# A change to a kernel

A Trainium2 kernel in raw Bass. Each change is traced through the code before it is run; then its result is given, and at the end why.

## The inputs

From the reference program:

~~~python
D_MODEL = 1024
BATCH = 1
SEQ = 512
DEPTH = 2
DEC_BATCH = 8
DEC_SEQ = 8
PAST_LEN = 2048
PAGE_SIZE = 128
N_A = DEPTH // 2
N_B = DEPTH - N_A
MEM_W = D_MODEL // 4
H_MEM = 4
MEM_HD = MEM_W // H_MEM
N_MEM = 256
RET_HD = 128
H_RET = (D_MODEL - MEM_W) // RET_HD
RET_W = H_RET * RET_HD
RET_CHUNK = 128
V_HD = 128
H_MLA = (D_MODEL - MEM_W) // V_HD
MLA_W = H_MLA * V_HD
Q_LORA = 384
KV_LORA = 256
NOPE = 128
ROPE = 64
Q_BLOCK = 128
D_FF = 4 * D_MODEL
ROPE_BASE = 10000.0
EPS = 1e-6
kernel_name = 'yoco_retention_mla_memory_decoder_step'
F32 = jnp.float32
~~~

The reference program's inputs, by name, type and shape:

~~~text
x_prompt: float32 [1, 512, 1024]
x_sample: float32 [8, 8, 1024]
mem_prompt: float32 [1, 256, 1024]
state_ret: float32 [1, 8, 6, 128, 128]
cache_mla: float32 [160, 128, 320]
cache_mem_k: float32 [2, 8, 256, 4, 64]
cache_mem_v: float32 [2, 8, 256, 4, 64]
page_table: int32 [8, 16]
a_norm1: float32 [1, 1024]
a_w_in: float32 [1, 1024, 3328]
a_w_out: float32 [1, 1024, 1024]
b_norm1: float32 [1, 1024]
b_w_in: float32 [1, 1024, 640]
b_q_norm: float32 [1, 384]
b_w_qb: float32 [1, 384, 1152]
b_w_out: float32 [1, 1024, 1024]
kv_norm: float32 [1024]
w_dkv: float32 [1024, 320]
kv_a_norm: float32 [256]
w_uk: float32 [6, 256, 128]
w_uv: float32 [6, 256, 128]
mem_norm: float32 [2, 1024]
w_mem_k: float32 [2, 1024, 256]
w_mem_v: float32 [2, 1024, 256]
mlp_norm: float32 [2, 1024]
w_up: float32 [2, 1024, 4096]
w_down: float32 [2, 4096, 1024]
final_norm: float32 [1024]
~~~

## The kernel

This version passes the check below. Parts that the changes do not touch are left out, as marked.

~~~python
from contextlib import ExitStack
import numpy as np
import concourse.bass as bass
from concourse import mybir
F32 = mybir.dt.float32
F32R = mybir.dt.float32r
I32 = mybir.dt.int32
ALU = mybir.AluOpType
ACT = mybir.ActivationFunctionType
AX = mybir.AxisListType.X
P = 128
D = 1024
KD = D // P
SEQ, NB, TS = 512, 8, 8
NS = NB * TS
ROWS = SEQ + NS
HALF = ROWS // 2
RT = SEQ // P
DEPTH = 2
H_MEM, MEM_HD, NMEM, MEM_W = 4, 64, 256, 256
H_RET, RET_W = 6, 768
H_MLA, Q_LORA, KV, NOPE, ROPE = 6, 384, 256, 128, 64
# ... lines 23 to 32 left out
MEM_UNITS = 2 * RT
UNITS = MEM_UNITS + RT * H_MLA
# ... lines 35 to 38 left out
SLOT = [0] + [(1, 2, 3, 0, 4)[(n - 1) % 5] for n in range(1, CHUNKS)]
# ... lines 40 to 42 left out
CHUNK = 512
# ... lines 44 to 64 left out
A_XH = A_RES + ACTS
A_XL = A_XH + ACTS
A_MH = A_XL + ACTS
A_ML = A_MH + ACTS
# ... lines 69 to 71 left out
A_KT = A_WL + NSPLIT * KD * P * 4
A_MROW = A_KT + DEPTH * 2 * NMEM * 4
A_IDENT = A_MROW + DEPTH * 2 * 512 * 4
# ... lines 75 to 77 left out
A_RSTD = A_VEC + 256
A_SS = A_RSTD + TILE
A_SQ = A_SS + TILE
A_T1 = A_SQ + TILE
A_T2 = A_T1 + TILE
# ... lines 83 to 88 stand in the diff
class Count:
    def __init__(self, sem):
        self.sem, self.n, self.lap, self.i, self.at = sem, 0, 0, None, 0
    def enter(self, i, lap):
        self.i, self.lap, self.at = i, lap, self.n
# ... lines 94 to 96 left out
    def value(self):
        return self.n if self.i is None else self.i * self.lap + self.n
def at(pos, i, lap=LAP):
    return pos if i is None else i * lap + pos
def halves(ap):
    return ap.rearrange("p (a b) -> p a b", a=2)
def build(nc, t, o):
    with ExitStack() as ctx:
# ... lines 105 to 108 left out
        def sem(name):
            return ctx.enter_context(nc.semaphore(name))
# ... lines 111 to 113 left out
        mh = sb("mh", [P, KD, ROWS], F32R, A_MH)
        ml = sb("ml", [P, KD, ROWS], F32R, A_ML)
# ... lines 116 to 118 left out
        kT = sb("kT", [P, DEPTH, 2, NMEM], F32, A_KT)
        mrow = sb("mrow", [P, DEPTH, 2, 2 * MEM_W], F32, A_MROW)
        ident = sb("ident", [P, P], F32, A_IDENT)
# ... lines 122 to 128 left out
        qm = sb("qm", [P, 2, ROWS], F32, A_QM)
# ... lines 130 to 184 left out
        mem = []
        for layer in range(DEPTH):
            tk = area((A_XH, b0)[layer])
            m = {}
            if layer == 0:
                m = dict(E=sb("memE0", [P, 2, NMEM], F32, A_SS),
                         PT=sb("memPT0", [P, 2, 2 * P], F32, A_SS + 2048))
# ... lines 192 to 209 left out
        CH = 8 * CKR * 4
# ... lines 211 to 213 left out
        mE = sb("mE", [P, 2, CHUNK], F32, A_XH + 2 * CH)
        mPT = sb("mPT", [P, 2, CHUNK], F32, A_RSTD)
# ... lines 216 to 224 left out
        ps = ctx.enter_context(nc.psum_tensor("ps", [P, 8, 512], F32))
# ... lines 226 to 237 left out
        h_hi, h_lo = sem("h_hi"), sem("h_lo")
        ss_ps, std_ready = sem("ss_ps"), sem("std_ready")
        mem_hi, mem_lo = sem("mem_hi"), sem("mem_lo")
        kv_rows_ps, kv_rows = sem("kv_rows_ps"), sem("kv_rows")
        out_dma, y_out = sem("out_dma"), sem("y_out")
        gate_tanh = sem("gate_tanh")
        me_sc, me_max, me_exp, me_norm = sem("me_sc"), sem("me_max"), sem("me_exp"), sem("me_norm")
        me_tr, me_pt, me_pv, me_hi, me_lo = sem("me_tr"), sem("me_pt"), sem("me_pv"), sem("me_hi"), sem("me_lo")
        ms_kc = [sem(f"ms_kc{n}") for n in range(4)]
        ms_vc = [sem(f"ms_vc{n}") for n in range(4)]
        ms_q, ms_tr, ms_kT = sem("ms_q"), sem("ms_tr"), sem("ms_kT")
        ms_sc, ms_max, ms_exp, ms_ptr, ms_pt, ms_pv, ms_o, ms_otr, ms_hi, ms_lo = (
            sem(f"ms_{n}") for n in ("sc", "max", "exp", "ptr", "pt", "pv", "o", "otr", "hi", "lo"))
        s0_in = sem("s0_in")
        s_out = sem("s_out")
        r_rows, r_act, r_dve, r_sc, r_masked, r_kv, r_st, r_up, r_state, r_o = (
            sem(f"r_{n}") for n in ("rows", "act", "dve", "sc", "masked", "kv", "st", "up", "state", "o"))
        r_var, r_std, r_norm, r_back, r_mix, r_hi, r_lo = (
            sem(f"r_{n}") for n in ("var", "std", "norm", "back", "mix", "hi", "lo"))
        b_in, uk_in, uk_tr, uk_T = sem("b_in"), sem("uk_in"), sem("uk_tr"), sem("uk_T")
        c_done = sem("c_done")
        c_tr, c_row = sem("c_tr"), sem("c_row")
        qa_hi, qa_lo, qr_ready = sem("qa_hi"), sem("qa_lo"), sem("qr_ready")
        kv_ps, kv_act, kv_dve = sem("kv_ps"), sem("kv_act"), sem("kv_dve")
        ab_ps, l_q = sem("ab_ps"), sem("l_q")
        u_sc, u_max, u_exp, u_norm, u_tr, u_pt, u_pv, u_hi, u_lo = (
            sem(f"u_{n}") for n in ("sc", "max", "exp", "norm", "tr", "pt", "pv", "hi", "lo"))
        pg_in = [[sem(f"pg_in{n}_{bb}") for bb in range(2)] for n in range(5)]
        uv_in, uvs_in, table_in = sem("uv_in"), sem("uvs_in"), sem("table_in")
        l_tr, l_keys_act, l_keys_dve, l_new, l_probs, l_back, l_sc, l_max, l_exp, l_alpha, l_pv, l_o, l_fin = (
            sem(f"l_{n}") for n in ("tr", "keys_act", "keys_dve", "new", "probs", "back", "sc", "max", "exp", "alpha", "pv", "o", "fin"))
        uv_ps, uv_hi, uv_lo = sem("uv_ps"), sem("uv_hi"), sem("uv_lo")
# ... lines 270 to 289 left out
        def t_done(what):
            kind, n, u = what
# ... lines 292 to 299 stand in the diff
        def _(sp):
            def load(m, src, i=None, k=KD):
                if m >= NRAW or i is not None:
                    sp.wait_ge(wlo_ready, at(m - NRAW + 1, i))
                sp.dma_start(raw[:, m % NRAW, 0:k, :], src).then_inc(w_loaded[m % NRAW], 16)
            sp.dma_start(ident[:, :], t["c_ident"]).then_inc(mem_in, 16)
# ... lines 306 to 314 left out
            for h in range(H_RET):
# ... lines 316 to 360 left out
            for n in range(1, CHUNKS):
# ... lines 362 to 364 left out
                elif SLOT[n] == 4:
                    sp.wait_ge(out_dma, 16 * (2 * DEPTH + 2))
                    sp.wait_ge(u_sc, MEM_UNITS)
# ... lines 368 to 385 left out
        def _(pool):
# ... lines 387 to 432 left out
            pool.wait_ge(s_out, 32 * H_RET)
            pool.wait_ge(r_lo, H_RET)
# ... lines 435 to 446 left out
        def _(pe):
            mm = pe.matmul
            def dense(m, hi, lo, n=HALF, i=None, ready=None, k=None, part=None, half=None, final=None):
# ... lines 450 to 465 left out
                if final in part:
                    last.then_inc(left_ready if half == 0 else acc_ready, 1)
# ... lines 468 to 475 left out
            for n in range(4 + KD + 1):
# ... lines 477 to 489 left out
                else:
                    for kk in range(KD):
                        last = pe.transpose(ps[:, b, NS * kk:NS * kk + NS], xsrow[:, P * kk:P * kk + P], ident[0:NS, 0:NS])
# ... lines 493 to 496 left out
            mm(ps[:, 4, 0:NMEM], ones[:, :], ss[:, 0:NMEM], start=True, stop=True).then_inc(ss_ps, 1)
            for layer in range(DEPTH):
                for j in range(4):
                    dense(M_MEM + 4 * layer + j, lambda kk, col, n: mh[:, kk, NMEM * layer:NMEM * layer + n],
                          lambda kk, col, n: ml[:, kk, NMEM * layer:NMEM * layer + n], n=NMEM,
                          ready=(mem_lo, lambda kk: 8 * layer + kk + 1))
            def kv_to_rows(m):
                if m >= 2:
                    pe.wait_ge(kv_rows, m - 1)
                src = kT[:, m // 4, m % 2, :] if m % 4 < 2 else vT[:, 2 * (m // 4) + m % 2, :]
                for r in range(2):
                    last = pe.transpose(ps[:, 6 + m % 2, P * r:P * r + P], src[:, P * r:P * r + P], ident[:, :])
                last.then_inc(kv_rows_ps, 1)
            stats(2 * KD)
            for j in range(2):
                dense(M_Z + j, tiles(xh), tiles(xl), ready=(x_lo, lambda kk: kk + 1) if j == 0 else None)
# ... lines 513 to 538 stand in the diff
                pe.wait_ge(ms_kc[b % 4], 16 * (2 * layer + b // 4 + 1))
                if b >= 2:
                    pe.wait_ge(ms_kT, NB * layer + b - 1)
# ... lines 542 to 546 left out
                for j in range(2):
                    for r in range(2):
                        last = pe.transpose(ps[:, 4 + b % 2, 256 * j + P * r:256 * j + P * r + P],
                                            kc[:, b % 4, r, P * j:P * j + P], ident[:, :])
                last.then_inc(ms_tr, 1)
            def sample_scores(layer, g):
                G, mb = 2 * layer + g, mem[layer]
                pe.wait_ge(ms_kT, NB * layer + 4 * g + 4)
                pe.wait_ge(*((ms_exp, G) if g else (ms_q, layer + 1)))
                for j in range(2):
                    for bq in range(4):
                        last = mm(ps[32 * bq:32 * bq + 32, 6, 0:NMEM], mb["qblk"][:, j, 4 * g + bq, :], mb["kcT"][bq][:, j, :],
# ... lines 559 to 584 left out
            def ret_rows(h):
# ... lines 586 to 594 left out
                mm(ps[0:NS, 6, 256:256 + NS], zk[:, SEQ:ROWS], zq[:, SEQ:ROWS], start=True, stop=True).then_inc(r_rows, 1)
# ... lines 596 to 601 left out
            def ret_kv(h):
# ... lines 603 to 607 left out
                for half in range(2):
                    rows = slice(32 * half, 32 * half + 32)
                    mm(ps[rows, 6, 0:P], aTs[:, rows], vrs[:, :], start=True, stop=False)
                for b in range(NB // 2):
                    for half in range(2):
                        rows = slice(32 * half, 32 * half + 32)
                        last = mm(ps[rows, 6, 0:P], qexp[:, 4 * half + b, :], s0[:, 4 * half + b, :], start=False, stop=(b == NB // 2 - 1))
                last.then_inc(r_kv, 1)
            def ret_update(h):
                pe.wait_ge(r_masked, h + 1)
                pe.wait_ge(r_st, h + 1)
                for half in range(2):
                    rows = slice(32 * half, 32 * half + 32)
                    last = mm(ps[:, 4 + half, :], krs[rows, :], vexp[rows, :, :].rearrange("p b e -> p (b e)"), start=True, stop=True)
                last.then_inc(r_up, 1)
            def ret_out(h):
                pe.wait_ge(r_state, h + 1)
                for n in range(RT):
                    last = mm(ps[:, 4, P * n:P * n + P], aT[:, n, :], vrow[:, n, :], start=True, stop=(n == 0))
                    if n:
                        last = mm(ps[:, 4, P * n:P * n + P], qd[:, P * n:P * n + P], st[:, n - 1, :], start=False, stop=True)
                last.then_inc(r_o, 1)
            def ret_back(h):
                pe.wait_ge(r_norm, h + 1)
                for n in range(RT):
                    pe.transpose(ps[:, 5, P * n:P * n + P], onorm[:, n, :], ident[:, :])
                pe.transpose(ps[:, 6, 0:NS], onorm[0:NS, RT, :], ident[0:NS, 0:NS]).then_inc(r_back, 1)
            def z_tile(h, part, middle=None):
                for ks in (range(KD // 2), range(KD // 2, KD)):
                    dense(M_Z + 2 + 4 * h + part, tiles(xh), tiles(xl), part=ks)
                    if middle and 0 in ks:
                        middle(h - 1)
            def first_turn(h):
                sample_turn(0, 1)
            sample_keys(0, 0)
            sample_keys(0, 1)
            z_tile(0, 0)
            sample_keys(0, 2)
            sample_keys(0, 3)
            sample_scores(0, 0)
            z_tile(0, 1)
# ... lines 649 to 654 left out
            z_tile(0, 2)
            sample_scores(0, 1)
            sample_back(0, 0)
            z_tile(0, 3, first_turn)
            sample_values(0, 1)
            for h in range(1, H_RET):
                for part in range(4):
                    u = unit_of(h, part)
# ... lines 663 to 672 stand in the diff
                        unit_values_a(u)
            def out_part(j, *part):
                dense(M_OUT[0] + j, tiles(mh), tiles(ml), part=part, final=H_RET - 1)
            last = H_RET - 1
            ret_rows(last)
            pe.wait_ge(me_lo, MEM_UNITS)
# ... lines 679 to 689 left out
            pe.wait_ge(r_lo, H_RET)
# ... lines 691 to 757 left out
            def turn(n):
# ... lines 759 to 764 left out
                if n <= RT:
                    rows = P if n < RT else NS
                    for c in range(2):
                        pe.transpose(ps[0:rows, bank, P * c:P * c + P], cT[:, c, P * n:P * n + rows], ident[:, :])
                    pe.transpose(ps[0:rows, bank, 2 * P:2 * P + 64], krz[0:64, 0, P * n:P * n + rows], ident[0:64, 0:64]).then_inc(c_tr, 1)
# ... lines 770 to 779 left out
            def key_or_value(e):
                if e >= 4:
                    pe.wait_ge((kv_act, kv_dve)[e % 2], (e - 4) // 2 + 1)
                for c in range(2):
                    if e < H_MLA:
                        last = mm(ps[:, e % 4, 0:SEQ], uk[:, c, e, :], cT[:, c, 0:SEQ], start=(c == 0), stop=(c == 1))
                    else:
                        r, half = (e - H_MLA) // 2, (e - H_MLA) % 2
                        last = mm(ps[:, e % 4, 0:3 * P], cT[:, c, P * r:P * r + P],
                                  uv[:, c, 3 * half:3 * half + 3, :].rearrange("p h v -> p (h v)"), start=(c == 0), stop=(c == 1))
# ... lines 790 to 795 left out
            for c in range(2):
                for h in range(H_MLA):
                    last = mm(ps[:, 6 + c, NS * h:NS * h + NS], ukT[:, h, P * c:P * c + P], qn[:, h, SEQ:ROWS], start=True, stop=True)
            last.then_inc(ab_ps, 1)
            pe.wait_ge(kv_act, ITEMS // 2)
            pe.wait_ge(kv_dve, ITEMS // 2)
            def unit_scores(q):
                if not 0 <= q < UNITS:
                    return
# ... lines 805 to 813 stand in the diff
                    keys = P * (i + 1)
                    mm(ps[:, q % 2, 0:keys], qn[:, h, P * i:P * i + P], kn[:, h, 0:keys], start=True, stop=False)
                    last = mm(ps[:, q % 2, 0:keys], qr[:, h // 2, P * i:P * i + P], krz[:, h % 2, 0:keys], start=False, stop=True)
                last.then_inc(u_sc, 1)
            def unit_turn(q):
                if not 0 <= q < UNITS:
                    return
                pe.wait_ge(u_norm, q + 1)
                if q:
# ... lines 823 to 831 stand in the diff
                last.then_inc(u_tr, 1)
            def unit_values(q):
# ... lines 834 to 848 stand in the diff
                        last = mm(ps[:, 3, 0:P], vrowB[:, j, P * h:P * h + P], mPT[:, q % 2, P * j:P * j + P], start=(j == 0), stop=(j == i))
                last.then_inc(u_pv, 1)
            def turned(kind, n, u=0):
# ... lines 852 to 857 left out
                if kind == "keys":
                    if u in (0, 2):
                        pe.wait_ge(pg_in[SLOT[n]][u // 2], 64 * SLOT[:n + 1].count(SLOT[n]))
                    for g in range(4):
                        bb, k, two = (4 * u + g) // 10, (4 * u + g) % 10 // 2, g % 2
                        rows = pages[SLOT[n]][bb][:, 2 * two:2 * two + 2, :].rearrange("p g n -> p (g n)")
                        last = pe.transpose(ps[:, bank, P * g:P * g + P], rows[:, P * k:P * k + P], ident[:, :])
                elif kind == "probs":
                    s = chunk_step(n)
                    pe.wait_ge(l_exp, s + 1)
                    for g in range(4):
                        last = pe.transpose(ps[:, bank, P * g:P * g + P], sE[:, s % 2, P * g:P * g + P], ident[:, :])
# ... lines 870 to 916 left out
            def page_values(n):
# ... lines 918 to 922 left out
                for g in range(4):
                    for bb in range(2):
                        last = mm(ps[64 * bb:64 * bb + 64, 7, 0:KV], sPT[:, s % 2, g, 64 * bb:64 * bb + 64], pages[SLOT[n]][bb][:, g, 0:KV],
                                  start=(g == 0), stop=(g == 3))
                last.then_inc(l_pv, 1)
            for n in range(-1, CHUNKS + 2):
# ... lines 929 to 932 left out
                page_values(n - 2)
                unit_values(2 * (n - 1))
                if n % 4 == 1:
                    turned("new", n // 4)
                unit_turn(2 * (n - 1) + 1)
                turned("keys", n, 3)
                unit_scores(2 * n + 1)
                new_scores(n)
                new_values(n - 1)
                turned("keys", n, 4)
                unit_scores(2 * (n + 1))
                if n % 4 == 2 and n > 2:
                    turned("back", n // 4 - 1)
# ... lines 946 to 952 stand in the diff
            dense(M_OUT[1] + 1, tiles(mh), tiles(ml), half=0)
            pe.wait_ge(uvs_in, 32)
            pe.wait_ge(l_back, PAIRS)
            pe.wait_ge(l_exp, 5 * PAIRS)
            for h in range(H_MLA):
                for c in range(2):
                    last = mm(ps[:, 6, NS * h:NS * h + NS], uvs[:, c, h, :], ols[:, c, h, :], start=(c == 0), stop=(c == 1))
            last.then_inc(uv_ps, 1)
            out_and_mlp(1)
            for first, stop in ((0, 2), (2, RT + 1)):
# ... lines 963 to 965 left out
                for r in range(first, stop):
                    rows = P if r < RT else NS
                    last = mm(ps[0:rows, 7, 64 * r:64 * r + 64], ss[:, P * r:P * r + rows], ones[:, 0:64], start=True, stop=True)
# ... lines 969 to 971 left out
                for n in range(2 * first, 2 * stop):
                    r, g = n // 2, n % 2
                    rows = P if r < RT else NS
# ... lines 975 to 980 left out
        def _(act):
            own = Count(act_own)
            def do(ins, count=own):
                ins.then_inc(count.sem, 1)
                count.n += 1
                act.wait_ge(count.sem, count.value())
# ... lines 987 to 1018 left out
            for kk in range(KD):
                head(mh[:, kk, NMEM:2 * NMEM], memT[:, kk, :], G_MEM + KD + kk, C[mem_hi])
# ... lines 1021 to 1026 left out
            for j in range(2):
                w_head(M_Z + j + 1)
                for m in range(4 * j, 4 * j + 4):
                    act.wait_ge(kv_rows_ps, m + 1)
                    col = MEM_W * (m % 4 // 2) + P * (m % 2)
                    do(f(mrow[:, m // 4, :, col:col + P], ps[:, 6 + m % 2, 0:2 * P].rearrange("p (r d) -> p r d", r=2), ACT.Copy), C[kv_rows])
            def unit_exp_a(u):
                act.wait_ge(me_max, u + 1)
                for b in range(2):
                    do(f(mem[0]["E"][:, b, :], ps[:, 7, 256 * b:256 * b + 256], ACT.Exp,
                         bias=vec[:, 4 + b:5 + b], scale=MEM_SCALE, accum_out=vec[:, 8 + b:9 + b]), C[me_exp] if b else own)
            def unit_turn_a(u):
# ... lines 1039 to 1047 stand in the diff
                    act.wait_ge(ms_sc, 2 * layer + 1)
                do(f(mem[layer]["kcT"][b % 4][:, :, :], ps[:, 4 + b % 2, :].rearrange("p (j m) -> p j m", j=2), ACT.Copy), C[ms_kT])
            def sample_exp(layer, g):
                G, mb = 2 * layer + g, mem[layer]
# ... lines 1052 to 1054 left out
            def sample_turn(layer, g):
                act.wait_ge(ms_ptr, 2 * layer + g + 1)
                do(f(mem[layer]["PTS"][:, :, :], ps[:, 7, 0:256].rearrange("p (r c) -> p r c", r=2), ACT.Copy), C[ms_pt])
            def sample_heads(layer, g):
                act.wait_ge(ms_otr, 2 * layer + g + 1)
                for a in range(2):
                    for j in range(2):
                        src = ps[64 * a:64 * a + 64, 7, P * j:P * j + P].rearrange("p (b h t) -> p b h t", b=4, h=H_MEM)[:, :, 2 * j + a, :]
                        dst = mh[64 * a:64 * a + 64, 6 + j, SEQ + 32 * g:SEQ + 32 * g + 32].rearrange("p (b t) -> p b t", b=4)
                        do(f(dst, src, ACT.Copy), C[ms_hi])
            def ret_rows(h):
                act.wait_ge(r_rows, h + 1)
                do(f(krow[:, :, :], ps[:, 4, :].rearrange("p (n d) -> p n d", n=RT), ACT.Copy, scale=kdec[:, h:h + 1]), C[r_act])
# ... lines 1068 to 1074 left out
            def z_tile(h, part, middle=None):
                m = M_Z + 2 + 4 * h + part
                w_head(m + 1)
                if middle:
                    middle(h - 1)
                if part == 3:
                    act.wait_ge(acc_free, m + 1)
                    do(f(t2[:, :], t1[:, :], ACT.Tanh, scale=0.5), C[gate_tanh])
# ... lines 1083 to 1086 left out
            z_tile(0, 0)
            sample_keys(0, 2)
            sample_keys(0, 3)
            z_tile(0, 1)
# ... lines 1091 to 1096 left out
            z_tile(0, 2)
            sample_heads(0, 0)
            sample_exp(0, 1)
            z_tile(0, 3, first_turn)
            for h in range(1, H_RET):
                for part in range(4):
                    u = unit_of(h, part)
# ... lines 1104 to 1113 stand in the diff
                    if u is not None and part % 2:
                        unit_values_a(u)
            last = H_RET - 1
# ... lines 1117 to 1120 left out
            def out_and_mlp(layer, g_next):
# ... lines 1122 to 1130 left out
                def group(base, i=None):
                    last = i is None
# ... lines 1133 to 1213 left out
            for e in range(0, ITEMS, 2):
# ... lines 1215 to 1217 left out
                else:
                    r, half = (e - H_MLA) // 2, (e - H_MLA) % 2
                    do(f(vrowB[:, r, 3 * P * half:3 * P * half + 3 * P], ps[:, e % 4, 0:3 * P], ACT.Copy), C[kv_act])
            def unit_exp(q):
                if not 0 <= q < UNITS:
                    return
                act.wait_ge(u_max, q + 1)
                if q >= 2:
                    act.wait_ge(u_tr, q - 1)
                v = 16 * (q % 2)
                if q < MEM_UNITS:
                    for b in range(2):
                        do(f(mE[:, q % 2, 256 * b:256 * b + 256], ps[:, q % 2, 256 * b:256 * b + 256], ACT.Exp,
                             bias=vec[:, v + 4 + b:v + 5 + b], scale=MEM_SCALE, accum_out=vec[:, v + 8 + b:v + 9 + b]),
                           C[u_exp] if b else own)
                else:
                    keys = P * ((q - MEM_UNITS) // H_MLA + 1)
                    do(f(mE[:, q % 2, 0:keys], ps[:, q % 2, 0:keys], ACT.Exp, bias=vec[:, v + 4:v + 5], scale=MLA_SCALE,
                         accum_out=vec[:, v + 8:v + 9]), C[u_exp])
            def unit_turn(q):
                if not 0 <= q < UNITS:
                    return
                act.wait_ge(u_tr, q + 1)
                if q >= 2:
                    act.wait_ge(u_pv, q - 1)
# ... lines 1243 to 1257 stand in the diff
                x = t_at["keys", n, u]
                act.wait_ge(l_tr, x + 1)
                if n >= 2:
                    act.wait_ge(l_sc, chunk_step(n - 2) + 1)
                do(f(cTs[n % 2][:, 4 * u:4 * u + 4, :], ps[:, 4 + x % 2, :].rearrange("p (g k) -> p g k", g=4), ACT.Copy), C[l_keys_act])
            def new_probs(n):
# ... lines 1264 to 1269 left out
                do(f(sPT[0:NEW, s % 2, 0, :], ps[0:NEW, 4 + x % 2, 0:P], ACT.Copy), C[l_new])
# ... lines 1271 to 1306 left out
            for first, stop in ((0, 2), (2, RT + 1)):
# ... lines 1308 to 1313 left out
                for r in range(first, stop):
                    rows = P if r < RT else NS
# ... lines 1316 to 1318 left out
                    act.dma_start(dst, yrow[r][0:rows, 512:D]).then_inc(y_out_act, 16)
        @block.vector
        def _(dve):
            own = Count(dve_own)
            def do(ins, count=own):
                ins.then_inc(count.sem, 1)
                count.n += 1
                dve.wait_ge(count.sem, count.value())
# ... lines 1327 to 1330 left out
            tt, stt, ts, copy = dve.tensor_tensor, dve.scalar_tensor_tensor, dve.tensor_scalar, dve.tensor_copy
# ... lines 1332 to 1384 left out
            do(tt(ropeC[:, :], ropeC[:, :], rstd[:, :], ALU.mult))
            do(tt(ropeS[:, :], ropeS[:, :], rstd[:, :], ALU.mult))
            for j in range(2):
                w_tail(M_Z + j + 1)
                scaled(M_Z + j, qm[:, j, :], rstd[:, :])
            def mem_queries(layer):
                qb = mem[layer]["qblk"]
                for a in range(2):
                    for j in range(2):
                        h = 2 * j + a
                        do(copy(qb[64 * a:64 * a + 64, j, :, TS * h:TS * h + TS],
                                qm[64 * a:64 * a + 64, j, SEQ:ROWS].rearrange("p (b t) -> p b t", t=TS)),
                           C[ms_q] if a and j else own)
            def unit_max_a(u):
                dve.wait_ge(me_sc, u + 1)
                do(dve.reduce_max(vec[:, 0:2], ps[:, 7, :].rearrange("p (b m) -> p b m", b=2), AX))
                do(ts(vec[:, 4:6], vec[:, 0:2], -MEM_SCALE, None, ALU.mult), C[me_max])
            def unit_norm_a(u):
                dve.wait_ge(me_exp, u + 1)
                do(dve.reciprocal(vec[:, 12:14], vec[:, 8:10]))
# ... lines 1405 to 1414 stand in the diff
                do(ts(vec[:, 33:34], vec[:, 32:33], -MEM_SCALE, None, ALU.mult), C[ms_max])
            def sample_sum(layer, g):
                dve.wait_ge(ms_exp, 2 * layer + g + 1)
                do(dve.reciprocal(vec[:, 35:36], vec[:, 34:35]))
            def sample_norm(layer, g):
                dve.wait_ge(ms_pv, 2 * layer + g + 1)
                do(ts(mem[layer]["OS"][:, :], ps[:, 7, 256:256 + MEM_W], vec[:, 35:36], None, ALU.mult), C[ms_o])
            def sample_low(layer, g):
                dve.wait_ge(ms_hi, 4 * (2 * layer + g + 1))
                for a in range(2):
                    for j in range(2):
                        src = ps[64 * a:64 * a + 64, 7, P * j:P * j + P].rearrange("p (b h t) -> p b h t", b=4, h=H_MEM)[:, :, 2 * j + a, :]
                        sl = (slice(64 * a, 64 * a + 64), 6 + j, slice(SEQ + 32 * g, SEQ + 32 * g + 32))
                        do(tt(ml[sl].rearrange("p (b t) -> p b t", b=4), src,
                              mh[sl].bitcast(F32).rearrange("p (b t) -> p b t", b=4), ALU.subtract),
                           C[ms_lo] if a and j else own)
            def ret_rows(h):
                zq = z[:, h % 2, 0, :]
                dve.wait_ge(r_rows, h + 1)
                do(ts(krs[:, :], ps[0:NS, 6, 0:P], kdec[0:NS, H_RET + h:H_RET + h + 1], None, ALU.mult))
# ... lines 1435 to 1461 left out
            def ret_out(h):
                def rows(n):
# ... lines 1464 to 1484 left out
            def z_tile(h, part, middle=None, end=None):
                m = M_Z + 2 + 4 * h + part
                w_tail(m + 1)
                if middle:
                    middle(h - 1)
                dst = z[:, h % 2, part, :]
                if part < 2:
                    dve.wait_ge(acc_ready, m + 1)
                    do(tt(halves(t1[:, :]), acc(m), halves(ropeC[:, :]), ALU.mult))
                    for a, b in ((0, 64), (64, 0)):
                        do(tt(halves(t2[a:a + 64, :]), acc(m)[b:b + 64], halves(ropeS[b:b + 64, :]), ALU.mult), C[acc_free] if a else own)
                    do(tt(dst, t1[:, :], t2[:, :], ALU.add))
                elif part == 2:
                    scaled(m, dst, rstd[:, :])
                else:
                    scaled(m, t1[:, :], rstd[:, :])
                if end:
                    end(h - 1)
                if part == 3:
                    dve.wait_ge(gate_tanh, h + 1)
                    do(stt(dst, t2[:, :], 1.0, t1[:, :], ALU.add, ALU.mult))
            do(dve.memset(gn[:, :], 1.0))
            do(dve.memset(mem[0]["qblk"][:, :, :, :], 0.0))
            mem_queries(0)
            z_tile(0, 0)
            sample_max(0, 0)
            sample_sum(0, 0)
            z_tile(0, 1)
            sample_norm(0, 0)
            z_tile(0, 2)
# ... lines 1515 to 1517 left out
            z_tile(0, 3)
            sample_norm(0, 1)
            for h in range(1, H_RET):
                for part in range(4):
                    u = unit_of(h, part)
# ... lines 1523 to 1536 stand in the diff
            for step in (ret_rows, ret_scores, ret_kv, ret_update, ret_out, ret_back):
                step(last)
            def add_residual(m, j, i=None):
                dve.wait_ge(acc_ready, at(m + 1, i))
                do(tt(halves(res[:, j, :]), halves(res[:, j, :]), acc(m), ALU.add), C[acc_free])
            def out_and_mlp(layer, g_next):
# ... lines 1543 to 1552 left out
                def group(base, i=None):
                    last = i is None
# ... lines 1555 to 1653 left out
            for k in range(ITEMS):
                if k <= RT:
                    rows = P if k < RT else NS
# ... lines 1657 to 1661 left out
                if k % 2:
# ... lines 1663 to 1665 left out
                    else:
                        r, half = (k - H_MLA) // 2, (k - H_MLA) % 2
# ... lines 1668 to 1674 left out
            def latent_queries(half, which, c, count=own):
                rows, src = (slice(0, P), slice(0, P)) if half is None else (slice(64 * half[0], 64 * half[0] + 64), slice(64 * half[1], 64 * half[1] + 64))
# ... lines 1677 to 1687 left out
            def unit_max(q):
# ... lines 1689 to 1691 left out
                dve.wait_ge(u_sc, q + 1)
                if q < MEM_UNITS:
                    do(dve.reduce_max(vec[:, v:v + 2], ps[:, q % 2, :].rearrange("p (b m) -> p b m", b=2), AX))
                    do(ts(vec[:, v + 4:v + 6], vec[:, v:v + 2], -MEM_SCALE, None, ALU.mult), C[u_max])
                else:
                    i = (q - MEM_UNITS) // H_MLA
                    last = ps[:, q % 2, P * i:P * i + P]
                    do(tt(last, last, diag[:, :], ALU.add))
                    do(dve.reduce_max(vec[:, v:v + 1], ps[:, q % 2, 0:P * (i + 1)], AX))
                    do(ts(vec[:, v + 4:v + 5], vec[:, v:v + 1], -MLA_SCALE, None, ALU.mult), C[u_max])
            def unit_norm(q):
                if not 0 <= q < UNITS:
                    return
                v = 16 * (q % 2)
                dve.wait_ge(u_exp, q + 1)
                if q < MEM_UNITS:
                    do(dve.reciprocal(vec[:, v + 12:v + 14], vec[:, v + 8:v + 10]))
                    E = mE[:, q % 2, :].rearrange("p (b m) -> p b m", b=2)
                    do(tt(E, E, vec[:, v + 12:v + 14].unsqueeze(2).to_broadcast([P, 2, NMEM]), ALU.mult), C[u_norm])
                else:
                    do(dve.reciprocal(vec[:, v + 12:v + 13], vec[:, v + 8:v + 9]))
# ... lines 1713 to 1728 stand in the diff
                x = t_at["keys", n, u]
                dve.wait_ge(l_tr, x + 1)
                if n >= 2:
# ... lines 1732 to 1741 left out
            def back(n):
                x = t_at["back", n, 0]
                dve.wait_ge(l_tr, x + 1)
                dve.wait_ge(u_pv, MEM_UNITS)
# ... lines 1746 to 1806 left out
            for first, stop in ((0, 2), (2, RT + 1)):
# ... lines 1808 to 1812 left out
                for r in range(first, stop):
                    rows = P if r < RT else NS
# ... lines 1815 to 1833 left out
    same = (r[:, None] // TS == r[None, :] // TS) & (r[None, :] >= r[:, None])
# ... lines 1835 to 1843 left out
    row = np.arange(P)
# ... lines 1845 to 1870 left out
~~~

## The check

Each version is built for the chip and then run in the instruction-level simulator with its race detector on. The run must end, and the outputs must be finite and agree with the reference within bounds. A version can fail by a data race, a semaphore race, a deadlock, NaN or inf, wrong values, a read of memory that it has not written, or a refusal by the build. The simulator fills memory that was never written with NaN and refuses most reads of bytes that still belong to an earlier tile.

## Change 1, to the kernel above

~~~diff
--- before.py
+++ after.py
@@ -83,6 +83,10 @@
 A_QM = A_T2 + TILE
 A_FREE = A_QM + 2 * TILE
 SB_END = 229344
+def unit_place(q):
+    if q < MEM_UNITS:
+        return q // 2, H_RET + q % 2
+    return (q - MEM_UNITS) // H_MLA, (q - MEM_UNITS) % H_MLA
 def unit_of(h, part):
     t = 4 * (h - 1) + part - 2
     return t // 2 if 0 <= t < 2 * MEM_UNITS else None
@@ -292,8 +296,6 @@
             if kind == "keys":
                 return (l_keys_dve, n + 1) if u == 3 else (l_keys_act, 4 * n + min(u, 3) + 1)
             return {"new": l_new, "probs": l_probs, "back": l_back}[kind], n + 1
-        def evicted(q):
-            return (q + 1) // 2 if q < MEM_UNITS else MEM_UNITS // 2 + q - MEM_UNITS + 1
         def wcols(w, col, k=KD):
             return w[0:k * P, col:col + P].rearrange("(k p) n -> p k n", p=P)
         @block.sync
@@ -513,26 +515,25 @@
                 for m in range(4 * j, 4 * j + 4):
                     kv_to_rows(m)
             def unit_scores_a(u):
-                i, a = u // 2, u % 2
+                i, b = u // 2, u % 2
                 pe.wait_ge(*((me_lo, u) if u else (ms_lo, 2)))
-                for b in range(2):
-                    last = mm(ps[:, 7, 256 * b:256 * b + 256], qm[64 * a:64 * a + 64, b, P * i:P * i + P],
+                for a in range(2):
+                    last = mm(ps[:, 7, 256 * a:256 * a + 256], qm[64 * a:64 * a + 64, b, P * i:P * i + P],
                               kT[64 * a:64 * a + 64, 0, b, :], start=True, stop=True)
                 last.then_inc(me_sc, 1)
             def unit_turn_a(u):
                 pe.wait_ge(me_norm, u + 1)
                 for r in range(2):
-                    for b in range(2):
-                        last = pe.transpose(ps[:, 7, P * (2 * r + b):P * (2 * r + b) + P], mem[0]["E"][:, b, P * r:P * r + P], ident[:, :])
+                    for a in range(2):
+                        last = pe.transpose(ps[:, 7, P * (2 * r + a):P * (2 * r + a) + P], mem[0]["E"][:, a, P * r:P * r + P], ident[:, :])
                 last.then_inc(me_tr, 1)
             def unit_values_a(u):
-                a = u % 2
                 pe.wait_ge(me_pt, u + 1)
-                for b in range(2):
-                    h = a + 2 * b
-                    for r in range(2):
-                        last = mm(ps[64 * a:64 * a + 64, 7, P * b:P * b + P], mrow[:, 0, r, MEM_W + 64 * h:MEM_W + 64 * h + 64],
-                                  mem[0]["PT"][:, r, P * b:P * b + P], start=(r == 0), stop=(r == 1))
+                for r in range(2):
+                    for a in range(2):
+                        h = a + 2 * (u % 2)
+                        last = mm(ps[64 * a:64 * a + 64, 7, 0:P], mrow[:, 0, r, MEM_W + 64 * h:MEM_W + 64 * h + 64],
+                                  mem[0]["PT"][:, r, P * a:P * a + P], start=(r == 0), stop=(r == 1))
                 last.then_inc(me_pv, 1)
             def sample_keys(layer, b):
                 kc = mem[layer]["kc"]
@@ -663,10 +664,10 @@
                     def middle(h):
                         if h == 0 and part == 0:
                             sample_back(0, 1)
+                        if u is not None:
+                            (unit_scores_a, unit_turn_a)[part % 2](u)
                         if part < 2:
                             (ret_rows, ret_kv)[part](h)
-                        if u is not None:
-                            (unit_scores_a, unit_turn_a)[part % 2](u)
                     z_tile(h, part, middle)
                     (ret_scores, ret_update, ret_out, ret_back)[part](h - 1)
                     if u is not None and part % 2:
@@ -805,9 +806,9 @@
                 if q >= 2:
                     pe.wait_ge(u_exp, q - 1)
                 if q < MEM_UNITS:
-                    i, a = q // 2, q % 2
-                    for b in range(2):
-                        last = mm(ps[:, q % 2, 256 * b:256 * b + 256], qm[64 * a:64 * a + 64, b, P * i:P * i + P],
+                    i, b = q // 2, q % 2
+                    for a in range(2):
+                        last = mm(ps[:, q % 2, 256 * a:256 * a + 256], qm[64 * a:64 * a + 64, b, P * i:P * i + P],
                                   kT[64 * a:64 * a + 64, 1, b, :], start=True, stop=True)
                 else:
                     i, h = (q - MEM_UNITS) // H_MLA, (q - MEM_UNITS) % H_MLA
@@ -823,9 +824,9 @@
                     pe.wait_ge(u_pt, q)
                 if q < MEM_UNITS:
                     for r in range(2):
-                        for b in range(2):
-                            last = pe.transpose(ps[:, 2, P * (2 * r + b):P * (2 * r + b) + P],
-                                                mE[:, q % 2, 256 * b + P * r:256 * b + P * r + P], ident[:, :])
+                        for a in range(2):
+                            last = pe.transpose(ps[:, 2, P * (2 * r + a):P * (2 * r + a) + P],
+                                                mE[:, q % 2, 256 * a + P * r:256 * a + P * r + P], ident[:, :])
                 else:
                     for j in range((q - MEM_UNITS) // H_MLA + 1):
                         last = pe.transpose(ps[:, 2, P * j:P * j + P], mE[:, q % 2, P * j:P * j + P], ident[:, :])
@@ -834,15 +835,14 @@
                 if not 0 <= q < UNITS:
                     return
                 pe.wait_ge(u_pt, q + 1)
-                if evicted(q - 1):
-                    pe.wait_ge(u_lo, evicted(q - 1))
+                if q:
+                    pe.wait_ge(u_lo, q)
                 if q < MEM_UNITS:
-                    a = q % 2
-                    for b in range(2):
-                        h = a + 2 * b
-                        for r in range(2):
-                            last = mm(ps[64 * a:64 * a + 64, 3, P * b:P * b + P], mrow[:, 1, r, MEM_W + 64 * h:MEM_W + 64 * h + 64],
-                                      mPT[:, q % 2, 256 * r + P * b:256 * r + P * b + P], start=(r == 0), stop=(r == 1))
+                    for r in range(2):
+                        for a in range(2):
+                            h = a + 2 * (q % 2)
+                            last = mm(ps[64 * a:64 * a + 64, 3, 0:P], mrow[:, 1, r, MEM_W + 64 * h:MEM_W + 64 * h + 64],
+                                      mPT[:, q % 2, 256 * r + P * a:256 * r + P * a + P], start=(r == 0), stop=(r == 1))
                 else:
                     i, h = (q - MEM_UNITS) // H_MLA, (q - MEM_UNITS) % H_MLA
                     for j in range(i + 1):
@@ -946,7 +946,7 @@
                 unit_turn(2 * n)
                 turned("probs", n - 1)
                 unit_values(2 * (n - 1) + 1)
-            pe.wait_ge(u_lo, evicted(UNITS - 1))
+            pe.wait_ge(u_lo, UNITS)
             pe.wait_ge(ms_lo, 4)
             dense(M_OUT[1], tiles(mh), tiles(ml), half=0)
             turned("back", PAIRS - 1)
@@ -1039,9 +1039,9 @@
                 act.wait_ge(me_tr, u + 1)
                 do(f(mem[0]["PT"][:, :, :], ps[:, 7, :].rearrange("p (r c) -> p r c", r=2), ACT.Copy), C[me_pt])
             def unit_values_a(u):
-                i, rows = u // 2, slice(64 * (u % 2), 64 * (u % 2) + 64)
+                i, h = u // 2, H_RET + u % 2
                 act.wait_ge(me_pv, u + 1)
-                do(f(mh[rows, 6:8, P * i:P * i + P], ps[rows, 7, 0:2 * P].rearrange("p (b r) -> p b r", b=2), ACT.Copy), C[me_hi])
+                do(f(mh[:, h, P * i:P * i + P], ps[:, 7, 0:P], ACT.Copy), C[me_hi])
             def sample_keys(layer, b):
                 act.wait_ge(ms_tr, NB * layer + b + 1)
                 if b == 4:
@@ -1104,10 +1104,10 @@
                     def middle(h):
                         if h == 0 and part == 0:
                             sample_heads(0, 1)
+                        if u is not None:
+                            (unit_exp_a, unit_turn_a)[part % 2](u)
                         if part == 0:
                             ret_rows(h)
-                        if u is not None:
-                            (unit_exp_a, unit_turn_a)[part % 2](u)
                     z_tile(h, part, middle)
                     if part >= 2:
                         (ret_out, ret_back)[part - 2](h - 1)
@@ -1243,15 +1243,11 @@
                 keys = CHUNK if q < MEM_UNITS else P * ((q - MEM_UNITS) // H_MLA + 1)
                 do(f(mPT[:, q % 2, 0:keys], ps[:, 2, 0:keys], ACT.Copy), C[u_pt])
             def unit_values(q):
-                if not 0 <= q < UNITS or (q < MEM_UNITS and q % 2 == 0):
+                if not 0 <= q < UNITS:
                     return
                 act.wait_ge(u_pv, q + 1)
-                if q < MEM_UNITS:
-                    i = q // 2
-                    do(f(mh[:, 6:8, P * i:P * i + P], ps[:, 3, 0:2 * P].rearrange("p (b r) -> p b r", b=2), ACT.Copy), C[u_hi])
-                else:
-                    i, h = (q - MEM_UNITS) // H_MLA, (q - MEM_UNITS) % H_MLA
-                    do(f(mh[:, h, P * i:P * i + P], ps[:, 3, 0:P], ACT.Copy), C[u_hi])
+                i, h = unit_place(q)
+                do(f(mh[:, h, P * i:P * i + P], ps[:, 3, 0:P], ACT.Copy), C[u_hi])
             def keys(n, u):
                 if not 0 <= n < CHUNKS:
                     return
@@ -1405,10 +1401,9 @@
                 E = mem[0]["E"]
                 do(tt(E[:, :, :], E[:, :, :], vec[:, 12:14].unsqueeze(2).to_broadcast([P, 2, NMEM]), ALU.mult), C[me_norm])
             def unit_values_a(u):
-                i, rows = u // 2, slice(64 * (u % 2), 64 * (u % 2) + 64)
+                i, h = u // 2, H_RET + u % 2
                 dve.wait_ge(me_hi, u + 1)
-                do(tt(ml[rows, 6:8, P * i:P * i + P], ps[rows, 7, 0:2 * P].rearrange("p (b r) -> p b r", b=2),
-                      mh[rows, 6:8, P * i:P * i + P].bitcast(F32), ALU.subtract), C[me_lo])
+                do(tt(ml[:, h, P * i:P * i + P], ps[:, 7, 0:P], mh[:, h, P * i:P * i + P].bitcast(F32), ALU.subtract), C[me_lo])
             def sample_max(layer, g):
                 dve.wait_ge(ms_sc, 2 * layer + g + 1)
                 do(dve.reduce_max(vec[:, 32:33], ps[:, 6, 0:NMEM], AX))
@@ -1523,14 +1518,16 @@
                     def middle(h):
                         if h == 0 and part == 0:
                             sample_low(0, 1)
+                        if u is not None and part % 2 == 0:
+                            unit_max_a(u)
                         if part < 2:
                             (ret_rows, ret_kv)[part](h)
                         if u is not None and part % 2 == 0:
-                            unit_max_a(u)
+                            unit_norm_a(u)
                     def end(h):
                         (ret_scores, ret_update, ret_out, ret_back)[part](h)
-                        if u is not None:
-                            (unit_norm_a, unit_values_a)[part % 2](u)
+                        if u is not None and part % 2:
+                            unit_values_a(u)
                     z_tile(h, part, middle, end)
             last = H_RET - 1
             w_tail(M_OUT[0] + 1)
@@ -1713,16 +1710,11 @@
                     E = mE[:, q % 2, 0:P * ((q - MEM_UNITS) // H_MLA + 1)]
                     do(ts(E, E, vec[:, v + 12:v + 13], None, ALU.mult), C[u_norm])
             def unit_values(q):
-                if not 0 <= q < UNITS or (q < MEM_UNITS and q % 2 == 0):
+                if not 0 <= q < UNITS:
                     return
-                dve.wait_ge(u_hi, evicted(q))
-                if q < MEM_UNITS:
-                    i = q // 2
-                    do(tt(ml[:, 6:8, P * i:P * i + P], ps[:, 3, 0:2 * P].rearrange("p (b r) -> p b r", b=2),
-                          mh[:, 6:8, P * i:P * i + P].bitcast(F32), ALU.subtract), C[u_lo])
-                else:
-                    i, h = (q - MEM_UNITS) // H_MLA, (q - MEM_UNITS) % H_MLA
-                    do(tt(ml[:, h, P * i:P * i + P], ps[:, 3, 0:P], mh[:, h, P * i:P * i + P].bitcast(F32), ALU.subtract), C[u_lo])
+                dve.wait_ge(u_hi, q + 1)
+                i, h = unit_place(q)
+                do(tt(ml[:, h, P * i:P * i + P], ps[:, 3, 0:P], mh[:, h, P * i:P * i + P].bitcast(F32), ALU.subtract), C[u_lo])
             def keys(n, u):
                 if not 0 <= n < CHUNKS:
                     return
~~~

### Trace

1. The diff, hunk by hunk.
   - `unit_place(q)` is added and `evicted` removed.
   - PE `unit_scores_a`, `unit_turn_a`, `unit_values_a` (bank 7): a unit was one partition half `a` over both `b`; it is now one `b` over both halves.
   - The PE, ACT and DVE `middle` bodies move the unit call ahead of `ret_rows`/`ret_kv`, and DVE `unit_norm_a` moves from `end` to `middle`.
   - PE `unit_scores` (banks 0 and 1), `unit_turn` (bank 2) and `unit_values` (bank 3) get the same re-pairing; the bank 3 guard becomes `u_lo >= q`, and the last wait `u_lo >= UNITS`.
   - ACT and DVE `unit_values_a`/`unit_values` evict one `[128,128]` tile per unit into `mh`/`ml` at `h`.

2. Head mapping. Before, unit (i, a) put head `a + 2*b` into partitions 64a..64a+63 of `mh[:, 6 + b]`. Now `u % 2` is `b`, head `h = a + 2 * (u % 2)`, output rows 64a, destination `H_RET + u % 2`. For u=0, heads 0 and 1 land in tile 6; for u=1, heads 2 and 3 in tile 7. The layout is the same, so values agree.

3. Softmax columns. Scores put half `a` at columns 256a; the reduce, the exp bias `vec[:, 4+b]` and the sums index the same 256-column blocks. The transposes put (r, a) at P*(2r+a), and `PT[:, r, P*a...]` reads that block. Consistent for u=0, for a middle u and for u=7.

4. PV accumulation. Order is (r=0,a=0), (r=0,a=1), (r=1,a=0), (r=1,a=1), in bank 7 columns 0..127 (bank 3 in the later block). Does the second `start=True` clear the first group's bits? The Trainium skill's PSUM page says the clear covers the bank times the 32-partition quadrants written: a=0 writes quadrants 0 and 1, a=1 quadrants 2 and 3. The two open groups are therefore independent. The stationary operands span all 128 partitions, so these differ only in column tile, and the same page allows different column tiles in one bank at once. Closed.

5. Count of `u_hi` and `u_lo`. ACT now increments `u_hi` once per q and DVE `u_lo` once per q. MEM_UNITS is 8 and UNITS 8 + 24 = 32. PE for q=0 skips the guard; q=1 waits `u_lo >= 1`; q=31 waits 31; the tail waits 32. DVE waits `u_hi >= q+1`. Bank 3 is not overwritten before its eviction. For q=8, `unit_place` gives (0, 0), and q=31 gives (3, 5), as before.

6. Order of the moved calls: is there a cycle? h=1, part 2 is u=0 (t=0). PE: first half of the dense, `unit_scores_a(0)`; DVE: `unit_max_a` waits `me_sc`; ACT: `unit_exp_a` waits `me_max`; DVE: `unit_norm_a` waits `me_exp`. Nothing in that chain needs a later PE step. At a part 0 (h=2, u=1): PE gives scores then `ret_rows`; DVE does max, then `ret_rows` on `r_rows`, then norm; ACT does exp before its `ret_rows`. PE reaches `ret_rows` without waiting for norm. At odd parts PE `unit_turn_a` waits `me_norm`, issued by DVE in the previous part. No cycle appears in the printed lines.

7. Single `E`, `PT`, `vec`: E of unit u+1 is written only after `me_max` u+2, hence after scores that wait `me_lo >= u+1`; by then unit u has passed its transposes and PV. Bank 7 is guarded by the same `me_lo` wait. Closed.

8. Score matmuls. `for a in range(2): last = mm(ps[:, 7, 256 * a:256 * a + 256], qm[64 * a:64 * a + 64, b, ...], kT[64 * a:64 * a + 64, 0, b, :], ...)`. Both operands of a=0 start at partition 0 with K=64, and of a=1 at partition 64 with K=64. These are row tiles 0 and 64. Both write all 128 partitions of bank 7, at columns 0..255 and 256..511. Does anything separate them? They are consecutive on the PE queue with no wait between; only the last increments `me_sc`.

9. The Trainium skill's PSUM page states that different row tiles are not able to access the same PSUM bank at the same time, that software must synchronise them, and that two such writes of one tiling mode into one bank and quadrant raise a collision. The tensor-engine page adds that matmuls in distinct row groups run concurrently, with starts about 4 ns apart, so queue order does not keep the writes apart. Each of these streams 256 columns, so they overlap for most of their length.

10. Before the change, `a` was fixed in a unit: both matmuls used one row group, which serialises them. Between units `me_lo` stood. Other printed row-split code respects the rule: `ret_update` uses rows 0 and 32 but writes `ps[:, 4 + half, :]`, two banks. In the MLA scores `krz[:, h % 2, ...]` is read over all partitions. So the old pairing kept row tiles out of a shared bank and the new one does not.

11. The same fault stands in `unit_scores` for q < 8: `ps[:, q % 2, 256 * a...]` with both halves in one bank. The first instance met is u=0 at h=1, part 2. Remaining accesses: the transposes and evictions use all 128 partitions; `mh[:, h, ...]` writes are disjoint from the sample columns at SEQ and up.

12. Weighing. Mapping, counts, PV groups and queue order all close. The two row tiles writing one bank without a wait occur on every unit and every schedule, first at `unit_scores_a(0)`. If the conflict is checked, the forecast is a PSUM bank conflict between two PE writes; the remaining doubt is only whether the simulator models row-tile concurrency.

Verdict before the run: it fails with a data race (chance of passing: 12 in 100).

### Result

The version failed with a data race.

~~~text
PsumBankConflict: PSUM bank conflict (core 0): PE WRITE(ps) and the earlier PE WRITE(ps) both use PSUM bank 7, partitions 0-31, and nothing orders them: the earlier instruction is PE instruction #779 and engine PE is only synchronized with PE instructions through #728. PSUM collision: two Tensor Engine matmuls from different row tiles (stationary operands at SBUF partitions 0 and 64, tiling mode 64x128) write the same PSUM bank quadrant (partitions 0-127 and 0-127) without ordering. The PE array runs different row tiles of one tiling mode concurrently; on trn2 this is NRT error 1004 (PSUM_COLLISION) at 4 or more fp32 columns per matmul and silently wrong sums at 1-2 columns.
Prior Instruction I-3455 :  PE Matmult wait:S[ms_lo]>=2 out=[dt.float32@ps_set+3584:[[4096, 128], [1, 256]]] in=[dt.float32@kT_57_set:[[1024, 64], [1, 256]], dt.float32@qm_67_set:[[1152, 64], [1, 128]]] start_tensor_calc=True stop_tensor_calc=True tile_size=(64, 128) tile_position=(0, 0) 
Current Instruction I-3456 :  PE Matmult out=[dt.float32@ps_set+3840:[[4096, 128], [1, 256]]] in=[dt.float32@kT_57_set+65536:[[1024, 64], [1, 256]], dt.float32@qm_67_set+73728:[[1152, 64], [1, 128]]] start_tensor_calc=True stop_tensor_calc=True tile_size=(64, 128) tile_position=(64, 0)  update:S[me_sc]++1
~~~

## Trying a fix

Steps 8 and 9 found it: matmuls #779 (I-3455, operands at partition 0) and I-3456 (partition 64) of `unit_scores_a(0)` share bank 7, with PE synchronized only through #728. Each pair needs a completion wait between its halves; step 11's twin in `unit_scores` too.

~~~diff
--- before.py
+++ after.py
@@ -247,4 +247,5 @@
         gate_tanh = sem("gate_tanh")
         me_sc, me_max, me_exp, me_norm = sem("me_sc"), sem("me_max"), sem("me_exp"), sem("me_norm")
+        me_half, u_half = sem("me_half"), sem("u_half")
         me_tr, me_pt, me_pv, me_hi, me_lo = sem("me_tr"), sem("me_pt"), sem("me_pv"), sem("me_hi"), sem("me_lo")
         ms_kc = [sem(f"ms_kc{n}") for n in range(4)]
@@ -519,6 +520,10 @@
                 pe.wait_ge(*((me_lo, u) if u else (ms_lo, 2)))
                 for a in range(2):
+                    if a:
+                        pe.wait_ge(me_half, u + 1)
                     last = mm(ps[:, 7, 256 * a:256 * a + 256], qm[64 * a:64 * a + 64, b, P * i:P * i + P],
                               kT[64 * a:64 * a + 64, 0, b, :], start=True, stop=True)
+                    if a == 0:
+                        last.then_inc(me_half, 1)
                 last.then_inc(me_sc, 1)
             def unit_turn_a(u):
@@ -809,6 +814,10 @@
                     i, b = q // 2, q % 2
                     for a in range(2):
+                        if a:
+                            pe.wait_ge(u_half, q + 1)
                         last = mm(ps[:, q % 2, 256 * a:256 * a + 256], qm[64 * a:64 * a + 64, b, P * i:P * i + P],
                                   kT[64 * a:64 * a + 64, 1, b, :], start=True, stop=True)
+                        if a == 0:
+                            last.then_inc(u_half, 1)
                 else:
                     i, h = (q - MEM_UNITS) // H_MLA, (q - MEM_UNITS) % H_MLA
~~~

The first half's completion raises its own semaphore to u + 1 or q + 1, and the second half waits for exactly that, so the two row tiles cannot overlap in either block. The wait depends only on an earlier PE instruction, so it adds no cycle, and `me_sc` and `u_sc` keep their counts. Two more semaphores are taken, likely within the 256 on the core, of which some are reserved. The remaining risk is a hidden fault in the moved calls or in left-out lines. Chance of passing: 85 in 100.

The patched version passed the check.

The run confirms that the patched version builds, ends and agrees with the reference, with both new semaphores; it was not run on a chip. The patch cures the fault. It keeps the new pairing and orders the two score matmuls of each memory unit, with no PE work placed inside the wait. The try's "needs a completion wait" is too strict: a separate bank for each row tile would also keep the two writes apart. The `u_half` hunk was not tested alone, so the run does not prove that it was needed. No further printed place needs the same mend.

## Why change 1 failed

The Trainium skill's PSUM page gives the rule: different row tiles of one tiling mode may not write one bank and quadrant together. Before the change a unit's two score matmuls shared one `a`, hence one row tile, and the `me_lo` wait stood between bank 7 units. The failing version would go wrong on the chip too: at 256 fp32 columns both sources give PSUM_COLLISION, error 1004 (not run).

The trace in hindsight. The forecast was right. Steps 8 and 9 decided it and hold. Step 10 is false in "kept row tiles out of a shared bank": units of both halves wrote bank 7 in turn, held apart by `me_lo`; only banks 0 and 1 (`q % 2` equal to `a`) had one 64-row tile each from the memory units. Step 12 is false in "occur on every unit": it holds for the 16 memory units, 8 per layer, not the 24 MLA units, whose operands span all partitions. The result settles step 12's doubt whether row-tile concurrency is modelled. The second place, in step 11, was never reported by a run; the patched version closes it with `u_half`. Step 6 rests partly on left-out lines, and the pass shows no cycle in the patched version.

To carry over. When a change regroups matmuls of one tiling mode so that stationary operands starting at different partitions write one PSUM bank and quadrant, check that the later one waits for the earlier one's completion, directly or through another engine's semaphore, or that an explicit drain stands between them, or that each row tile has its own bank; disjoint columns and TensorE queue order do not separate such row tiles.
